# A change to a kernel

A Trainium2 kernel in raw Bass. Each change is traced through the code before it is run; then its result is given, and at the end why.

## The inputs

From the reference program:

~~~python
D_MODEL = 1024
BATCH = 1
SEQ = 256
DEPTH = 2
CHUNK = 64
D_MIX = D_MODEL
POOL_WINDOWS = (2, 4, 8, 16)
N_POOL_GROUPS = len(POOL_WINDOWS)
D_POOL = D_MIX // 4
POOL_GC = D_POOL // N_POOL_GROUPS
D_SGU = D_MIX // 2
SGU_HEADS = 4
SGU_HD = D_SGU // SGU_HEADS
SGU_BLOCK = 128
D_CONV = D_MIX - D_POOL - D_SGU
CONV_W = 3
D_IN = D_POOL + 2 * D_SGU + 3 * D_CONV
SPLITS = (D_POOL, D_POOL + D_SGU, D_POOL + 2 * D_SGU, D_POOL + 2 * D_SGU + D_CONV, D_POOL + 2 * D_SGU + 2 * D_CONV)
D_FF = (7 * D_MODEL) // 2
N_EXPERTS = 8
TOP_K = 2
N_DENSE = (DEPTH + 1) // 2
N_MOE = DEPTH // 2
EPS = 1e-6
Q_BLOCK = 128
D_MIX_2 = D_MODEL
N_HEADS = 8
QK_NOPE = 64
QK_ROPE = 32
QK_DIM = QK_NOPE + QK_ROPE
V_DIM = 64
Q_LORA = 384
KV_LORA = 256
ATTN_W = N_HEADS * V_DIM
CONV_W_2 = D_MIX_2 - ATTN_W
CONV_K = 31
D_FF_2 = 2816
ROPE_THETA = 10000.0
IN_COLS = Q_LORA + KV_LORA + QK_ROPE + 2 * CONV_W_2
_drawn_inputs = setup_inputs
def setup_inputs(seed=0):
    out = dict(first_inputs(seed))
    for name, value in second_inputs(seed + 1).items():
        if name != "x":
            out[name + "_2"] = value
    return out
def setup_inputs(seed=0):
    import zlib
    import numpy as np
    out = dict(_drawn_inputs(seed))
    spreads = {}
    factors = {'sgu_ln_b': 2.846,
     'router_b': 3.614,
     'ffn1_norm_2': 4.349,
     'mix_norm_2': 4.208,
     'q_latent_norm_2': 8.0,
     'kv_latent_norm_2': 8.0,
     'q_norm_2': 8.0,
     'k_norm_2': 8.0,
     'conv_ln_g_2': 4.111,
     'conv_ln_b_2': 4.411,
     'ffn2_norm_2': 5.109}
    for name, (base, spread) in spreads.items():
        noise = np.random.default_rng([zlib.crc32(name.encode()), seed]).standard_normal(out[name].shape)
        drawn = base * np.exp(spread * noise) if base else spread * noise
        out[name] = __import__('jax').numpy.asarray(drawn.astype(out[name].dtype))
    for name, factor in factors.items():
        out[name] = (out[name] * factor).astype(out[name].dtype)
    return out
~~~

## The kernel

This version passes the check below. Parts that the changes do not touch are left out, as marked.

~~~python
from contextlib import ExitStack
import numpy as np
import concourse.bass as bass
from concourse import mybir
F32 = mybir.dt.float32
F32R = mybir.dt.float32r
I32 = mybir.dt.int32
ACT = mybir.ActivationFunctionType
ALU = mybir.AluOpType
AX = mybir.AxisListType.X
P = 128
T = 256
TT = T // P
D = 1024
KD = D // P
F1 = 3584
F2 = 2816
FW = 256
NE = 8
PIECE = KD * FW
RING = 6
HRING = 3
# ... lines 23 to 25 left out
PAD = 16
# ... lines 27 to 36 left out
STEPS1 = F1 // FW
STEPS2 = F2 // FW
# ... lines 39 to 45 left out
MIX2_SIZES = (KD * FW,) * 6 + (KD * 160, 2 * D, 2 * NH * QK, NH * QK) + (2 * D,) * 4
# ... lines 47 to 52 left out
def plan():
    stages = []
    at = dict(B=0, S=0, M=0, W=0, F=0)
    def stage(kind, layer, pieces, steps=0, **more):
# ... lines 57 to 59 left out
        at["M"] += kind != "post"
        at["W"] += kind not in ("post", "moe")
        at["F"] += steps if kind in ("ffn1", "ffn2a", "ffn2b") else 0
    for l in range(2):
        stage("mix1", l, MIX1_PIECES)
        if l == 0:
            stage("ffn1", 0, 3 * STEPS1, STEPS1, n=STEPS1)
        else:
            stage("moe", 0, 3 * STEPS1 * NE, STEPS1 * NE, n=STEPS1)
    stage("post", 0, 0)
    for l in range(2):
        stage("ffn2a", l, 3 * STEPS2, STEPS2, n=STEPS2)
        stage("mix2", l, MIX2_PIECES)
# ... lines 73 to 75 left out
def build(nc, A, rope, out):
    stages = plan()
    with ExitStack() as ctx:
# ... lines 79 to 82 left out
        raw = sb("raw", [P, RING, PIECE])
        lo = nc.alloc_sbuf_tensor_at("lo", [P, RING, PIECE], F32R, offset=nc.sbuf_base - 4 * RING * PIECE)
        hi = sb("hi", [P, HRING, PIECE], F32R)
        x = sb("x", [P, TT, D])
        xn = sb("xn", [P, TT, D])
        xhl = sb("xhl", [P, KD, 2 * T], F32R)
        xh, xl = xhl[:, :, 0:T], xhl[:, :, T:2 * T]
# ... lines 90 to 99 left out
        before = sb("before", [P, P])
# ... lines 101 to 117 left out
        routw = sb("routw", [P, KD, NE])
        rwh = sb("rwh", [P, KD, NE], F32R)
        rwl = sb("rwl", [P, KD, NE], F32R)
# ... lines 121 to 164 left out
        apad = s1("apad", [P, 2, PAD + T])
        w2 = s1("w2", [P, 2, PAD + T])
        w4 = s1("w4", [P, 2, PAD + T])
        w8 = s1("w8", [P, 2, PAD + T])
        w16 = s1("w16", [P, 2, PAD + T])
# ... lines 170 to 188 left out
        xT = nc.alloc_sbuf_tensor_at("xT", [P, KD, T], F32, offset=base)
# ... lines 190 to 212 left out
        bank = [banks[:, i, :] for i in range(8)]
# ... lines 214 to 218 left out
        class Ring:
            def __init__(self, tag):
                self.raw_full = [sem(f"{tag}raw_full{s}") for s in range(RING)]
                self.hi_done = sem(f"{tag}hi_done")
                self.lo_done = sem(f"{tag}lo_done")
                self.multiplied = sem(f"{tag}multiplied")
# ... lines 225 to 239 left out
        main = Ring("")
# ... lines 241 to 259 left out
        xl_done = sem("xl_done")
# ... lines 261 to 274 left out
        def gain_of(st):
# ... lines 276 to 278 left out
            if st["kind"] == "moe":
                return A["norm2_g"][1]
            return A[{"mix1": "norm1_g", "ffn1": "norm2_g", "ffn2a": "ffn1_norm_2", "mix2": "mix_norm_2",
                      "ffn2b": "ffn2_norm_2"}[st["kind"]]][l]
        whole_at = [st["B"] + m for st in stages if st["kind"] == "mix2" for m in MIX2_WHOLE]
        def split_no(S, c):
            return c - sum(w < c for w in whole_at) if S is main else c
        def hslot(S, c):
            return split_no(S, c) % HRING
# ... lines 288 to 298 left out
        for st in real:
            put(3, ("gain", st["M"]), gain_of(st), KD)
        for p in posts[:2]:
            put(3, ("post", p["layer"]), gain_of(p), KD)
        for l in range(2):
            put(0, ("group", l), A["group_g"][l], KD)
            put(0, ("cw", l), A["conv_w"][l].rearrange("a c -> (a c)"), CW * 2)
            put(0, ("cb", l), A["conv_b_2"][l], 4)
            put(0, ("clg", l), A["conv_ln_g_2"][l], 4)
            put(0, ("clb", l), A["conv_ln_b_2"][l], 4)
            put(0, ("ql", l), A["q_latent_norm_2"][l], QL // P)
            put(0, ("kvl", l), A["kv_latent_norm_2"][l], KVL // P)
            put(0, ("sb", l), A["sgu_b"][l].rearrange("h i -> (h i)"), SH)
            put(1 + l, ("cw2", l), A["conv_w_2"][l].rearrange("a c -> (a c)"), CK * 4)
        def col(name, i, n=1):
            tile, at = where[name]
            return chan[:, tile, at + i:at + i + n]
        def after(st):
            return next((n for n in stages[st["Q"] + 1:] if n["kind"] != "post"), None)
        def weights_of(st):
            l = st["layer"]
            if st["kind"] == "ffn1":
                return A["ffn_w_gate"], A["ffn_w_up"], A["ffn_w_down"]
# ... lines 322 to 328 stand in the diff
        Y_BANKS = (4, 0, 1, 5)
        def by_group(s):
            return s[:, 8:14].rearrange("p (t g) -> p t g", t=2)
        def bank_end(c, n):
            return min(n, c // 2 * 2 + 2)
        def whole(b):
            return b[:, :].rearrange("p (s t) -> p s t", s=2)
        def both(b):
            return banks[:, b:b + 2, 0:T]
        def rbc_over(n):
            return rbc[:, :].unsqueeze(1).to_broadcast([P, n, T])
        def turned_h():
            return bank[TURNED_H][:, 0:2 * P].rearrange("p (s t) -> p s t", s=2)
        SPILL = dict(kind="moe", layer=0, n=STEPS1, B=RING, S=1)
        def sp_load(sp, S, c, i, src, n):
            if not isinstance(i, int) or c >= RING:
                sp.wait_ge(S.multiplied, c - RING + 1 + 6 * i)
            sp.dma_start(raw[:, c % RING, 0:n], src).then_inc(S.raw_full[c % RING], 16)
# ... lines 347 to 357 left out
        def sp_ffn(sp, S, st, wg, wu, wd, e=0):
# ... lines 359 to 376 left out
        def _(sp):
            for st in stages:
                k, l = st["kind"], st["layer"]
                if k == "mix1":
                    for m in range(MIX1_PIECES):
                        sp_load(sp, main, st["B"] + m, 0, A["mix1_pieces"][l, m], PIECE)
                elif k == "mix2":
# ... lines 384 to 388 left out
                elif k == "moe":
# ... lines 390 to 399 left out
                elif k in ("ffn1", "ffn2a", "ffn2b"):
# ... lines 401 to 406 left out
        def act_hi(act, S, c, i, n=PIECE):
            act.wait_ge(S.raw_full[c % RING], 16 * (c // RING + 1 + i))
            if not isinstance(i, int) or c >= HRING:
                act.wait_ge(S.multiplied, split_back(S, c, HRING) + 1 + 6 * i)
            nc.scalar.copy(hi[:, hslot(S, c), 0:n], raw[:, c % RING, 0:n]).then_inc(S.hi_done, 1)
        def act_silu(act, S, c, i, t):
            act.wait_ge(S.multiplied, c + 1 + 6 * i)
            act.wait_ge(S.hf_done, t)
            nc.scalar.activation(sg[:, 0, :], bank[GATE][:, 0:FW], ACT.Silu).then_inc(S.sg_done, 1)
        def act_round_h(act, S, c, i, t, turned0=0):
            act.wait_ge(S.multiplied, c + 1 + 6 * i)
# ... lines 418 to 428 left out
        def act_ffn(act, st):
            B, n, S0, F0 = st["B"], st["n"], st["S"], st["F"]
            def gate(j, c, i):
                act.wait_ge(main.multiplied, c + 1 + 6 * i)
# ... lines 433 to 437 left out
            def up(j, c, i):
                act.wait_ge(main.multiplied, c + 1 + 6 * i)
# ... lines 440 to 445 left out
            def step(j, m, q):
                gate(j, gate_at(B, m), q)
                up(j, gate_at(B, m) + 1, q)
                act.wait_ge(main.multiplied, rows_at(B, m - 1) + 1 + 6 * q)
# ... lines 450 to 455 left out
            if after(st):
# ... lines 457 to 459 left out
        def last_steps(act, st, step, round_h, gate, up):
            B, n = st["B"], st["n"]
            def of(j, m, q):
# ... lines 463 to 466 left out
                act.wait_ge(main.multiplied, gate_at(B, m) + 2)
                act.wait_ge(gsum_made, st["F"] + j + 1)
                nc.scalar.copy(part[:, :, :], banks[:, UP2:UP2 + 2, T:2 * T]).then_inc(part_done, 1)
                act.wait_ge(main.multiplied, rows_at(B, m - 1) + 1)
                round_h(j)
            return of
        def act_norm(act, st):
            M, post = st["M"], post_before(st)
            nc.scalar.preload_act_table(ACT.Sqrt)
            for k in range(KD):
                act.wait_ge(turned, 4 * M + k // 2 + 1)
                nc.scalar.activation(xh[:, k, :], bank[TURN[k // 2]][:, k % 2 * T:(k % 2 + 1) * T], ACT.Copy,
                                     scale=col(("gain", M), k)).then_inc(xh_done, 1)
            for t in range(TT):
                if M:
                    act.wait_ge(x_done, 4 * M)
# ... lines 483 to 486 left out
            if post:
                for t in range(TT):
                    act.wait_ge(ev("xg_done"), TT * post["layer"] + t + 1)
                    act.wait_ge(ssq_done, TT * M + t + 1)
# ... lines 491 to 494 left out
            act.wait_ge(var_done, M + 1)
# ... lines 496 to 507 left out
        def act_gathered(act, S, e, halves=(0, 1)):
            for b in halves:
                act.wait_ge(S.gathered, 4 * e + b + 1)
                nc.scalar.copy(xh[:, 4 * b:4 * b + 4, 0:P],
                               bank[4 + b][:, :].rearrange("p (k s) -> p k s", k=4)).then_inc(S.gh_done, 1)
        def act_experts(act, S, st):
# ... lines 514 to 520 left out
            def expert(e, last):
# ... lines 522 to 539 left out
                act.wait_ge(S.multiplied, B + 3 * n + 6 * i0)
# ... lines 541 to 552 left out
        def act_mix1(act, st):
# ... lines 554 to 556 left out
            act.wait_ge(main.multiplied, B + 4)
            act.wait_ge(rt_done, st["M"] + 1)
# ... lines 559 to 581 left out
            for i in range(2):
                act.wait_ge(main.multiplied, B + 7 + i)
# ... lines 584 to 590 left out
            turned_y(lambda k: xh[:, k, :], MIDDLE, 2)
            act_hi(act, main, B + 11, 0)
        def act_mix2(act, st):
# ... lines 594 to 596 left out
            act.wait_ge(xl_done, 8 * (st["M"] + 1))
            for k in range(KD):
                nc.scalar.activation(xT[:, k, :], bank[TURN[k // 2]][:, k % 2 * T:(k % 2 + 1) * T], ACT.Copy,
                                     scale=col(("gain", st["M"]), k)).then_inc(ev("xT_done"), 1)
# ... lines 601 to 614 left out
            act.wait_ge(main.multiplied, B + 5)
# ... lines 616 to 619 left out
            act.wait_ge(main.multiplied, B + 6)
# ... lines 621 to 625 left out
            act.wait_ge(main.multiplied, B + 7)
# ... lines 627 to 637 left out
            for n, (h, t) in enumerate(HALVES):
                if n < 3:
                    act.wait_ge(ev("qkv_mm"), 6 * l + n + 1)
                else:
                    act.wait_ge(main.multiplied, B + 8)
# ... lines 643 to 655 left out
            for n, (h, t) in enumerate(HALVES):
                if n < 3:
                    act.wait_ge(ev("qkv_mm"), 6 * l + 4 + n)
                else:
                    act.wait_ge(main.multiplied, B + 10)
# ... lines 661 to 693 left out
            for b in range(2):
                act.wait_ge(ev("cat_turned"), 4 * l + b + 1)
                nc.scalar.copy(xh[:, 2 * b:2 * b + 2, :], bank[b][:, :].rearrange(
# ... lines 697 to 700 left out
            for b in range(2):
# ... lines 702 to 707 left out
                nc.scalar.copy(xh[:, 4 + 2 * b:6 + 2 * b, :], acc[:, 2 * b:2 * b + 2, :]).then_inc(ev("cath_out"), 1)
            act_hi(act, main, B + 13, 0)
        @block.scalar
        def _(act):
# ... lines 712 to 717 left out
            for st in real:
# ... lines 719 to 722 left out
                if k == "mix1":
                    act_mix1(act, st)
                elif k == "mix2":
                    act_mix2(act, st)
                elif k == "moe":
# ... lines 728 to 742 left out
                        act.nop()
                    act.end_ifs()
                else:
                    act_ffn(act, st)
                if after(st) and k not in ("ffn1", "ffn2a", "ffn2b"):
                    act_ahead(act, after(st))
            act_last_norm(act)
        def pe_cols(pe, S, c, i, bk, w, free=()):
            pe.wait_ge(S.lo_done, split_no(S, c) + 1 + 6 * i)
            for s, v in free:
                pe.wait_ge(s, v)
            r, hr = c % RING, hslot(S, c)
            for s in range(2):
                o = bank[bk][:, s * w:(s + 1) * w]
                for k in range(KD):
                    a = k * FW + s * P
                    pe.matmul(o, hi[:, hr, a:a + P], xh[:, k, 0:w], start=(k == 0), stop=False)
# ... lines 760 to 765 stand in the diff
            for t in range(nt):
                o = bank[bk[t]][:, t * stride:t * stride + cn]
                for n, k in enumerate(ks):
                    wgt = slice(n * row + c0, n * row + c0 + cn)
                    tk = slice(t * P, t * P + P)
                    pe.matmul(o, xh[:, x0 + k, tk], hi[:, hr, wgt], start=(first and n == 0), stop=False)
                    pe.matmul(o, xh[:, x0 + k, tk], lo[:, r, wgt], start=False, stop=False)
                    mm = pe.matmul(o, xl[:, x0 + k, tk], hi[:, hr, wgt], start=False, stop=(last and n == len(ks) - 1))
            return mm
        def pe_cols2(pe, c, i, b, blocks=(0, 1)):
            r, hr = c % RING, hslot(main, c)
            for s in blocks:
                for k in range(KD):
                    a = k * FW + s * P
                    pe.matmul(bank[b + s][:, :], hi[:, hr, a:a + P], xhl[:, k, :], start=(k == 0), stop=False,
                              skip_group_check=True)
                    mm = pe.matmul(bank[b + s][:, 0:T], lo[:, r, a:a + P], xhl[:, k, 0:T], start=False,
                                   stop=(k == KD - 1), skip_group_check=True)
            return mm
        def pe_turn_x(pe, M, half):
            if M:
                pe.wait_ge(x_done, 4 * (M - 1) + 2 * half + 2)
            for k in range(4 * half, 4 * half + 4):
                for t in range(TT):
                    mm = pe.transpose(bank[TURN[k // 2]][:, k % 2 * T + t * P:k % 2 * T + t * P + P],
                                      x[:, t, k * P:k * P + P], ident[:, :])
                if k % 2:
                    mm.then_inc(turned, 1)
        def pe_last_rows(pe, st, c, ah, al):
            pe.wait_ge(main.lo_done, split_no(main, c) + 1)
            r, hr = c % RING, hslot(main, c)
            nxt = after(st)
            for n, (h, t) in enumerate(((0, 0), (0, 1), (1, 0), (1, 1))):
                if n == 3 and nxt:
                    pe_turn_x(pe, nxt["M"], 0)
                tk = slice(t * P, t * P + P)
                for s in range(2):
                    wgt = slice(s * D + h * 512, s * D + h * 512 + 512)
                    for a, w in ((ah, hi[:, hr]), (ah, lo[:, r]), (al, hi[:, hr])):
# ... lines 805 to 812 stand in the diff
            for t in range(TT):
                mm = pe.transpose(bank[R_BANK][:, t * P:t * P + P], rb[:, t, :], ident[:, :])
            mm.then_inc(rb_turned, 1)
        def pe_rows(pe, S, c, i, ah, al, nt, first=False, last=False):
            pe.wait_ge(S.lo_done, split_no(S, c) + 1 + 6 * i)
            r, hr = c % RING, hslot(S, c)
            for s in range(2):
                for t in range(nt):
                    tk = slice(t * P, t * P + P)
                    for h in range(2):
                        o = bank[DOWN[2 * t + h]][:, :]
                        wgt = slice(s * D + h * 512, s * D + h * 512 + 512)
                        pe.matmul(o, ah[:, s, tk], hi[:, hr, wgt], start=(first and s == 0), stop=False,
                                  skip_group_check=True)
                        pe.matmul(o, ah[:, s, tk], lo[:, r, wgt], start=False, stop=False, skip_group_check=True)
                    for h in range(2):
                        o = bank[DOWN[2 * t + h]][:, :]
                        wgt = slice(s * D + h * 512, s * D + h * 512 + 512)
                        mm = pe.matmul(o, al[:, s, tk], hi[:, hr, wgt], start=False, stop=(last and s == 1),
                                       skip_group_check=True)
            return mm.then_inc(S.multiplied, 1)
        def open_down(pe, nb):
            for b in range(nb):
                pe.matmul(bank[DOWN[b]][:, :], zeros[:, 0:P], zeros[:, :], start=True, stop=False,
                          skip_group_check=True)
        def pe_gate(pe, S, c, i, t):
            pe_by_token(pe, S, c, i, GATE, [(S.sg_done, t)]).then_inc(S.multiplied, 1)
        def pe_up(pe, S, c, i, t):
            pe_by_token(pe, S, c, i, UP, [(S.hf_done, t)]).then_inc(S.multiplied, 1)
        def pe_by_token(pe, S, c, i, bk, free):
            pe.wait_ge(S.lo_done, split_no(S, c) + 1 + 6 * i)
            for s, v in free:
                pe.wait_ge(s, v)
            return pe_toks(pe, S, c, (bk,), FW, nt=1)
# ... lines 847 to 856 left out
                pe_turn_h(pe, S, S0 + j - 1)
                pe_up(pe, S, gate_at(B, m) + 1, i0 + q, S0 + j)
                pe.wait_ge(S.hl_done, S0 + j)
                pe_rows(pe, S, rows_at(B, m - 1), i0 + q, hh, hl, 1)
            return step
        def pe_ffn(pe, st):
            B, n, S0, F0, M = st["B"], st["n"], st["S"], st["F"], st["M"]
            def step(j, m, q):
                g, u, d = gate_at(B, m), gate_at(B, m) + 1, rows_at(B, m - 1)
                pe.wait_ge(main.lo_done, split_no(main, g) + 1 + 6 * q)
                pe.wait_ge(gsum_made, F0 + j)
                pe_cols2(pe, g, q, GATE2).then_inc(main.multiplied, 1)
                pe.wait_ge(main.lo_done, split_no(main, u) + 1 + 6 * q)
                pe.wait_ge(usum_made, F0 + j)
                pe_cols2(pe, u, q, UP2).then_inc(main.multiplied, 1)
                pe.wait_ge(main.hl_done, S0 + j)
                pe_rows(pe, main, d, q, hh, hl, TT)
# ... lines 874 to 879 stand in the diff
                    pe.matmul(bank[GATE2 + s][:, :], hi[:, hr, a:a + P], xhl[:, k, :], start=(k == 0), stop=False,
                              skip_group_check=True)
                    mm = pe.matmul(bank[GATE2 + s][:, 0:T], lo[:, r, a:a + P], xhl[:, k, 0:T], start=False,
                                   stop=(k == KD - 1), skip_group_check=True)
            mm.then_inc(main.multiplied, 1)
            pe.wait_ge(main.lo_done, split_no(main, B + 1) + 1)
            pe_cols2(pe, B + 1, 0, UP2, (0,))
            pe_turn_r(pe, st)
            pe_cols2(pe, B + 1, 0, UP2, (1,)).then_inc(main.multiplied, 1)
            pe.wait_ge(rbc_done, sum(s["kind"] != "moe" for s in real[:M]) + 1)
            open_down(pe, 4)
            in_steps(pe, n, step)
            pe.wait_ge(main.hl_done, S0 + n)
            pe_last_rows(pe, st, B + 3 * n - 1, hh, hl)
        def pe_turn(pe, src, banks, chunks, signal):
            for k in chunks:
                for t in range(TT):
# ... lines 897 to 956 left out
                    pe_gather(pe, S, e + 1, S0 + n - 1)
                pe.wait_ge(S.hl_done, S0 + n)
                pe_rows(pe, S, B + 3 * n - 1, i0, hh, hl, 1, last=True)
                if not last:
                    begin(B + 3 * n, i0, e + 1)
                pe.wait_ge(S.yl_done, 2 * e + 2)
                if last:
                    for b in range(4):
                        spread(e, b)
                else:
                    step1(e + 1, before=e)
            begin(B, 0, 0)
            step1(0)
            with pe.Fori(0, NE - 1) as e:
                expert(e, False)
            expert(NE - 1, True)
        def pe_mix1(pe, st):
# ... lines 974 to 980 stand in the diff
                        pe.wait_ge(ev("y_raw"), 2 * l + 1)
                    pe.wait_ge(main.lo_done, split_no(main, n) + 1)
                    pe_toks(pe, main, n, (bk, bk), FW).then_inc(main.multiplied, 1)
                if m == 0:
                    pe_turn_r(pe, st)
                if m == 2:
                    pe.wait_ge(ev("pool_in"), l + 1)
                    pe.wait_ge(ev("poolw_in"), 64)
                    for t in range(TT):
                        for c in range(2):
                            mm = pe.matmul(bank[6][:, t * 256 + c * P:t * 256 + c * P + P], dT[:, c, t * P:t * P + P],
                                           poolw[:, l, c, :], start=True, stop=True)
                    mm.then_inc(ev("pool_out"), 1)
                if m == 3:
                    pe.wait_ge(ev("conv_in"), l + 1)
                    for t in range(TT):
                        for c in range(2):
# ... lines 998 to 1008 left out
                mm.then_inc(ev("sgu_out"), 1)
            pe.wait_ge(ev("yl_out"), 8 * l + 4)
            pe_rows(pe, main, B + 8, 0, yah[:, 0:2, :], yal[:, 0:2, :], TT, first=True)
            pe.wait_ge(ev("y_ready"), 2 * (l + 1))
            pe_turn(pe, y1, Y_BANKS, MIDDLE, ev("y_turned"))
            pe_rows(pe, main, B + 9, 0, yah[:, 2:4, :], yal[:, 2:4, :], TT)
            pe.wait_ge(ev("yl_out"), 8 * (l + 1))
            pe_rows(pe, main, B + 10, 0, xh[:, 2:4, :], xl[:, 2:4, :], TT)
            pe_last_rows(pe, st, B + 11, xh[:, 4:6, :], xl[:, 4:6, :])
        def pe_raw_wait(pe, c):
            pe.wait_ge(main.raw_full[c % RING], 16 * (c // RING + 1))
        def pe_whole_cols(pe, c, row, a0, n, out):
            for k in range(KD):
                mm = pe.matmul(out, raw[:, c % RING, k * row + a0:k * row + a0 + n], xT[:, k, :], start=(k == 0),
                               stop=(k == KD - 1))
            return mm
        def pe_mix2(pe, st):
            B, l = st["B"], st["layer"]
# ... lines 1027 to 1035 stand in the diff
                    mm = pe_whole_cols(pe, B + m, FW, s * P, P, bank[b][:, s * T:s * T + T])
                mm.then_inc(main.multiplied, 1)
            pe_raw_wait(pe, B + 6)
            pe_whole_cols(pe, B + 6, 160, 0, P, bank[7][:, 0:T])
            pe_whole_cols(pe, B + 6, 160, P, ROPE, bank[7][0:ROPE, T:2 * T]).then_inc(main.multiplied, 1)
            pe_raw_wait(pe, B + 7)
            pe.wait_ge(ev("lat_out"), 11 * l + 2)
            pe.wait_ge(ev("gate_out"), 8 * (l + 1))
            r = (B + 7) % RING
            for n, (h, t) in enumerate(HALVES):
                for k in range(2):
                    mm = pe.matmul(bank[KV_BANKS[t][h]][:, :], latT[:, 3 + k, t * P:t * P + P],
                                   raw[:, r, k * D + h * 512:k * D + h * 512 + 512], start=(k == 0), stop=(k == 1))
                mm.then_inc(ev("qkv_mm") if n < 3 else main.multiplied, 1)
                if n == 1:
                    pe.wait_ge(ev("lat_out"), 11 * (l + 1))
                    for g, cs in enumerate(((0, 1, 2), (3, 4))):
                        for u in range(TT):
# ... lines 1054 to 1065 left out
            for n, (h, t) in enumerate(HALVES):
                for k in range(3):
                    at = (k * NH * QK if k < 2 else 0) + h * 4 * QK
                    mm = pe.matmul(bank[Q_BANKS[t][h]][:, 0:4 * QK], latT[:, k, t * P:t * P + P],
                                   raw[:, (B + (8 if k < 2 else 9)) % RING, at:at + 4 * QK], start=(k == 0), stop=(k == 2))
                    if n == 3 and k >= 1:
                        mm.then_inc(main.multiplied, 1)
# ... lines 1073 to 1091 left out
            for i in range(NH + 2):
                if i < NH:
# ... lines 1094 to 1099 left out
                    pe.matmul(b[:, 0:P], qkT[0:QK, h, 0:P], qkT[0:QK, NH + h, 0:P], start=True, stop=False,
                              skip_group_check=True)
                    pe.matmul(b[:, 64:P], early[0:1, :], never[0:1, :], start=False, stop=True, skip_group_check=True)
                    pe.matmul(b[:, P:3 * P], qkT[0:QK, h, P:T], qkT[0:QK, NH + h, :], start=False, stop=False,
                              skip_group_check=True)
                    pe.matmul(b[:, P + 192:3 * P], early[0:1, :], never[0:1, :], start=False, stop=True,
                              skip_group_check=True).then_inc(ev("score_out"), 1)
# ... lines 1107 to 1132 left out
            pe_rows(pe, main, B + 10, 0, xh[:, 0:2, :], xl[:, 0:2, :], TT, first=True)
            pe.wait_ge(ev("c_ready"), l + 1)
            pe_turn(pe, xn, (None, None, 0, 1), range(4, 8), ev("cat_turned"))
            pe_rows(pe, main, B + 11, 0, xh[:, 2:4, :], xl[:, 2:4, :], TT)
            pe.wait_ge(ev("catl_out"), 4 * l + 4)
            pe_rows(pe, main, B + 12, 0, xh[:, 4:6, :], xl[:, 4:6, :], TT)
            pe_last_rows(pe, st, B + 13, xh[:, 6:8, :], xl[:, 6:8, :])
        def pe_router(pe):
            pe.wait_ge(ev("rwl_out"), 1)
            for t in range(TT):
                for k in range(KD):
                    for n, (a, b) in enumerate(((xh, rwh), (xh, rwl), (xl, rwh), (xl, rwl))):
                        mm = pe.matmul(bank[6][:, t * NE:t * NE + NE], a[:, k, t * P:t * P + P], b[:, k, :],
                                       start=(k == 0 and n == 0), stop=(k == KD - 1 and n == 3))
# ... lines 1147 to 1156 left out
            pe.wait_ge(ev("odd_rows_in"), 16 * len(staged[1::2]))
            for tile, n in enumerate(used):
                pe.transpose(bank[0][:, tile * P:tile * P + n], stage_rows[0:n, tile, :],
                             ident[0:n, 0:n]).then_inc(ev("chan_turned"), 1)
            pe.wait_ge(ev("ws_in"), 16)
            for l in range(2):
                for h in range(SH):
                    mm = pe.transpose(bank[(3, 1)[l]][:, h * P:h * P + P], stage_ws[:, l, h, :], ident[:, :])
                mm.then_inc(ev("ws_turned"), 1)
            pe.wait_ge(ev("const_pool"), N_POOL)
            pe.wait_ge(ev("const_vec"), N_VEC)
        @block.tensor
        def _(pe):
            pe.wait_ge(ev("ident_out"), 1)
            for t in range(TT):
                pe.wait_ge(x_loaded[t], 16)
            pe_turn_x(pe, 0, 0)
            pe_turn_x(pe, 0, 1)
# ... lines 1175 to 1181 stand in the diff
                elif k == "mix2":
                    pe_mix2(pe, st)
                elif k == "moe":
                    pe_router(pe)
                    pe.wait_ge(ev("h2l_out"), 2)
                    pe_experts(pe, main, st)
                    pe.wait_ge(ev("spill_known"), 1)
                    flag = pe.value_load(spill[0:1, 0:1])
                    with pe.If(flag > 0):
                        pe.wait_ge(main.added, 4 * NE + 1)
                        pe.wait_ge(ev("spill_set"), 1)
                        pe_experts(pe, again, SPILL)
                        pe.wait_ge(again.added, 4 * NE + 1)
# ... lines 1195 to 1201 stand in the diff
        def _(pool):
            g = nc.gpsimd
            n = 0
            def link(ins):
                nonlocal n
                n += 1
                ins.then_inc(pchain, 1)
                pool.wait_ge(pchain, n)
            def load_gain(q):
                pool.dma_start(gains[:, :], wide_gains[q].partition_broadcast(P)).then_inc(gain_in, 16)
            link(g.memset(ident[:], 0.0))
            g.affine_select(out=ident[:], in_=ident[:], compare_op=ALU.not_equal, fill=1.0, base=0,
                            pattern=[[-1, P]], channel_multiplier=1).then_inc(ev("ident_out"), 1)
            for tile, at, rows, ap in staged[1::2]:
                pool.dma_start(stage_rows[at:at + rows, tile, :], ap).then_inc(ev("odd_rows_in"), 16)
            pool.dma_start(stage_ws[:], A["sgu_w"].rearrange("l h i j -> i l h j")).then_inc(ev("ws_in"), 16)
            link(g.memset(ones[:], 1.0))
# ... lines 1219 to 1255 left out
        def _(dve):
            v = nc.vector
            count = [0]
            def note(ins):
                count[0] += 1
                ins.then_inc(chain, 1)
# ... lines 1262 to 1270 left out
            def lo_piece(S, c, i, n=PIECE):
                dve.wait_ge(S.hi_done, split_no(S, c) + 1 + 6 * i)
                v.tensor_tensor(lo[:, c % RING, 0:n], raw[:, c % RING, 0:n], hi[:, hslot(S, c), 0:n].bitcast(F32),
                                ALU.subtract).then_inc(S.lo_done, 1)
            def hidden(S, c, i, t):
                dve.wait_ge(S.sg_done, t + 1)
                dve.wait_ge(S.multiplied, c + 1 + 6 * i)
                dve.wait_ge(S.hl_done, t)
                v.tensor_tensor(hf[:, 0, :], sg[:, 0, :], bank[UP][:, 0:FW], ALU.mult).then_inc(S.hf_done, 1)
# ... lines 1280 to 1283 left out
            def step_of(S, st, e):
                B, S0, i0 = st["B"], st["S"] + st["n"] * e, st["n"] // 2 * e
                def step(j, m, q):
                    lo_piece(S, gate_at(B, m), i0 + q)
                    hidden(S, gate_at(B, m - 1) + 1, i0 + q, S0 + j - 1)
                    lo_piece(S, gate_at(B, m) + 1, i0 + q)
                    lo_piece(S, rows_at(B, m - 1), i0 + q)
                    rest_h(S, S0 + j - 1)
                return step
            def ffn(st):
                B, n, S0, F0 = st["B"], st["n"], st["S"], st["F"]
                def gate(j):
# ... lines 1296 to 1298 left out
                    v.tensor_tensor(gsum[:, :, :], gsum[:, :, :], rbc_over(2), ALU.mult).then_inc(gsum_done, 1)
                def scale(j):
                    dve.wait_ge(main.sg_done, S0 + j + 1)
                    v.tensor_tensor(sg[:, :, :], sg[:, :, :], rbc_over(2), ALU.mult).then_inc(sg_scaled, 1)
# ... lines 1303 to 1313 left out
                def step(j, m, q):
# ... lines 1315 to 1317 left out
                    lo_piece(main, c + 3, q)
                    scale(j)
                    up(j)
                    if not last or after(st):
                        lo_piece(main, c + 4, q)
                    rest(j)
                    if not last:
                        lo_piece(main, rows_at(B, m - 1) + 3, q)
                lo_piece(main, B + 2, 0)
                gate(0)
                lo_piece(main, B + 3, 0)
                scale(0)
                up(0)
                lo_piece(main, B + 4, 0)
                rest(0)
                in_steps(dve, n, step)
            def turned_rest_x(M, chunks):
                for k in chunks:
                    dve.wait_ge(xh_done, 8 * M + bank_end(k, KD))
                    v.scalar_tensor_tensor(xl[:, k, :], bank[TURN[k // 2]][:, k % 2 * T:(k % 2 + 1) * T],
                                           col(("gain", M), k), xh[:, k, :].bitcast(F32), ALU.mult,
                                           ALU.subtract).then_inc(xl_done, 1)
            def join(st, factor, end):
                nxt = after(st)
                for n, (h, t) in enumerate(((0, 0), (0, 1), (1, 0), (1, 1))):
                    if n == 3:
                        if nxt:
                            turned_rest_x(nxt["M"], range(4))
                        dve.wait_ge(main.multiplied, end)
# ... lines 1347 to 1351 left out
                if nxt:
                    turned_rest_x(nxt["M"], range(4, 8))
                    lo_piece(main, nxt["B"] + 1, 0)
            def norm(st):
                M, post = st["M"], post_before(st)
                if post:
                    dve.wait_ge(gain_in, 16 * (post["layer"] + 2))
                    dve.wait_ge(x_done, 4 * M)
                    for t in range(TT):
                        v.tensor_tensor(xn[:, t, :], x[:, t, :], gains[:, :], ALU.mult).then_inc(ev("xg_done"), 1)
                dve.wait_ge(ssq_done, TT * M + TT)
# ... lines 1363 to 1372 left out
                dve.wait_ge(std_done, M + 1)
# ... lines 1374 to 1379 left out
                if st["kind"] == "moe":
                    return
                n = sum(s["kind"] != "moe" for s in real[:M])
# ... lines 1383 to 1390 left out
                v.tensor_copy(rbc[:, :], bank[R_BANK][:, 0:T]).then_inc(rbc_done, 1)
                dve.wait_ge(rbc_done, n + 1)
            def last_norm():
                M = len(real)
                dve.wait_ge(ssq_done, TT * M + TT)
                v.tensor_scalar(var[:, 0:2], ssq[:, 0:2], 1.0 / D, EPS, ALU.mult, ALU.add).then_inc(var_done, 1)
                dve.wait_ge(std_done, M + 1)
                link(v.reciprocal(rstd[:, 0:2], std[:, 0:2]))
                dve.wait_ge(gain_in, 64)
                for t in range(TT):
                    v.scalar_tensor_tensor(x[:, t, :], x[:, t, :], rstd[:, t:t + 1], gains[:, :], ALU.mult,
                                           ALU.mult).then_inc(ev("out_ready"), 1)
            def turned_rest(dst, src, gain, high, signal):
                v.scalar_tensor_tensor(dst, src, gain, high.bitcast(F32), ALU.mult, ALU.subtract).then_inc(signal, 1)
            def mix1(st):
                B, l = st["B"], st["layer"]
                note(v.memset(apad[:, :, 0:PAD], 0.0))
                link(v.memset(zpad[:, :, 0:CW - 1], 0.0))
# ... lines 1409 to 1415 stand in the diff
                link(v.tensor_tensor(w2[:, :, 1:N], apad[:, :, 1:N], apad[:, :, 0:N - 1], ALU.add))
                link(v.tensor_tensor(w4[:, :, 3:N], w2[:, :, 3:N], w2[:, :, 1:N - 2], ALU.add))
                link(v.tensor_tensor(w8[:, 1, 7:N], w4[:, 1, 7:N], w4[:, 1, 3:N - 4], ALU.add))
                link(v.tensor_tensor(w16[:, 1, 15:N], w8[:, 1, 15:N], w8[:, 1, 7:N - 8], ALU.add))
                for g, wsum in enumerate((w2, w4, w8, w16)):
                    pr, c = slice(g % 2 * 64, g % 2 * 64 + 64), g // 2
                    note(v.tensor_tensor(dT[pr, c, :], wsum[pr, c, PAD:N], invc[pr, c, :], ALU.mult))
                settle()
                v.tensor_tensor(dT[:, :, :], dT[:, :, :], apad[:, :, PAD:N], ALU.subtract).then_inc(ev("pool_in"), 1)
                lo_piece(main, B + 4, 0)
                dve.wait_ge(main.multiplied, B + 3)
                link(v.tensor_tensor(gcT[:, :, :], bank[7][:, :].rearrange("p (c t) -> p c t", c=2),
                                     rbc2[:, :].unsqueeze(1).to_broadcast([P, 2, T]), ALU.mult))
                link(v.tensor_tensor(zpad[:, :, CW - 1:], gcT[:, :, :], bank[2][:, :].rearrange(
                    "p (c t) -> p c t", c=2), ALU.mult))
                for c in range(2):
                    note(v.tensor_scalar(zc[:, c, :], zpad[:, c, 0:T], col(("cw", l), c), None, ALU.mult))
                settle()
# ... lines 1434 to 1440 left out
                lo_piece(main, B + 5, 0)
# ... lines 1442 to 1453 left out
                lo_piece(main, B + 6, 0)
# ... lines 1455 to 1473 left out
                dve.wait_ge(main.multiplied, B + 6)
# ... lines 1475 to 1484 left out
                lo_piece(main, B + 7, 0)
# ... lines 1486 to 1499 left out
                lo_piece(main, B + 8, 0)
                lo_piece(main, B + 9, 0)
# ... lines 1502 to 1509 left out
                lo_piece(main, B + 10, 0)
                rest_y(lambda k: xl[:, k, :], lambda k: xh[:, k, :], MIDDLE, 4)
                lo_piece(main, B + 11, 0)
                lo_piece(main, B + MIX1_PIECES, 0)
# ... lines 1514 to 1574 left out
            def gathered_rest(S, e):
                for b in range(2):
                    dve.wait_ge(S.gathered, 4 * e + b + 3)
                    v.tensor_copy(xl[:, 4 * b:4 * b + 4, 0:P], bank[(6, 4)[b]][:, :].rearrange(
                        "p (k s) -> p k s", k=4)).then_inc(S.gl_done, 1)
            def experts(S, st, pass_):
# ... lines 1581 to 1583 left out
                if S is again:
                    lo_piece(S, B, 0)
                    lo_piece(S, B + 1, 0)
# ... lines 1587 to 1592 left out
                def expert(e, last):
# ... lines 1594 to 1604 left out
                    lo_piece(S, B + 3 * n - 1, i0)
                    if not last:
                        lo_piece(S, B + 3 * n, i0)
                    rest_h(S, S0 + n - 1)
                    if not last:
                        gathered_rest(S, e + 1)
                        lo_piece(S, B + 3 * n + 1, i0)
# ... lines 1612 to 1620 left out
                    lo_piece(S, gate_at(B, 1), i1)
                    hidden(S, B + 1, i1, S0 + n)
                    lo_piece(S, gate_at(B, 1) + 1, i1)
                    for b in range(3):
                        add(e, b)
                    lo_piece(S, rows_at(B, 0), i1)
# ... lines 1627 to 1631 left out
            def mix2(st):
# ... lines 1633 to 1637 left out
                lo_piece(main, B + 2, 0)
# ... lines 1639 to 1658 left out
                def gated(c):
                    dve.wait_ge(main.multiplied, B + c + 1)
# ... lines 1661 to 1669 left out
                lo_piece(main, B + 3, 0)
# ... lines 1671 to 1759 left out
                for h in range(NH):
# ... lines 1761 to 1768 left out
                    if h in (2, 4):
                        lo_piece(main, B + 10 + (h == 4), 0)
# ... lines 1771 to 1780 left out
                def cat_rest(b, src, to):
                    v.tensor_tensor(xl[:, to:to + 2, :], src, xh[:, to:to + 2, :].bitcast(F32),
# ... lines 1783 to 1800 left out
                lo_piece(main, B + 12, 0)
# ... lines 1802 to 1804 left out
                lo_piece(main, B + 13, 0)
                lo_piece(main, B + MIX2_PIECES, 0)
                join(st, 1.0, B + MIX2_PIECES)
            def constants():
                v.memset(zeros[:].bitcast(F32), 0.0).then_inc(ev("const_vec"), 1)
                for s, n in ((again.hi_done, RING), (again.lo_done, RING), (again.multiplied, RING),
# ... lines 1811 to 1813 left out
                for s in range(RING):
# ... lines 1815 to 1829 left out
                for st in real:
                    if post_before(st):
                        a, b = col(("gain", st["M"]), 0, KD), col(("post", post_before(st)["layer"]), 0, KD)
# ... lines 1833 to 1840 left out
            for s in range(2):
                lo_piece(main, s, 0)
            constants()
            turned_rest_x(0, range(KD))
            for st in real:
                k = st["kind"]
                norm(st)
                if k == "mix1":
                    mix1(st)
                elif k == "mix2":
                    mix2(st)
                elif k == "moe":
                    router(st)
                    experts(main, st, 0)
                    flag = dve.value_load(spill[0:1, 0:1])
                    with dve.If(flag > 0):
                        experts(again, SPILL, 1)
                        dve.nop()
                    dve.end_ifs()
                    mark(x_done, 4)
                    turned_rest_x(st["M"] + 1, range(KD))
                    lo_piece(main, after(st)["B"], 0)
                    lo_piece(main, after(st)["B"] + 1, 0)
                else:
                    ffn(st)
                    join(st, 1.0 if k == "ffn1" else 0.5, st["B"] + 3 * st["n"])
            last_norm()
N_SMALL = 8
N_POOL = 4
N_VEC = 2
NAMES = [
    "x", "norm1_g", "w_in", "pool_w", "pool_scale", "sgu_ln_g", "sgu_ln_b", "sgu_w", "sgu_b", "conv_w", "group_g",
    "w_out", "norm2_g", "ffn_w_gate", "ffn_w_up", "ffn_w_down", "router_w", "router_b", "moe_w_gate", "moe_w_up",
    "moe_w_down", "final_g", "ffn1_norm_2", "ffn1_w_gate_2", "ffn1_w_up_2", "ffn1_w_down_2", "mix_norm_2",
    "w_in_2", "q_latent_norm_2", "w_uq_2", "kv_latent_norm_2", "w_ukv_2", "q_norm_2", "k_norm_2", "conv_w_2",
    "conv_b_2", "conv_ln_g_2", "conv_ln_b_2", "w_out_2", "ffn2_norm_2", "ffn2_w_gate_2", "ffn2_w_up_2",
    "ffn2_w_down_2", "post_norm_2",
]
def by_cols(w, c0, n):
    return w[:, c0:c0 + n].reshape(-1, P, n).transpose(1, 0, 2).reshape(P, -1)
def by_picks(w, cols):
    return by_cols(np.concatenate([w[:, c:c + n] for c, n in cols], axis=1), 0, sum(n for _, n in cols))
def by_rows(w, r0, n):
    return w[r0:r0 + n].reshape(-1, P, w.shape[1]).transpose(1, 0, 2).reshape(P, -1)
def gate_pieces(w):
    return np.stack([by_cols(w, c, FW) for c in range(0, w.shape[1], FW)])
def down_pieces(w):
    return np.stack([by_rows(w, r, FW) for r in range(0, w.shape[0], FW)])
def laid_out(inputs):
    a = {name: np.asarray(inputs[name]) for name in NAMES}
    mix1 = [[by_cols(a["w_in"][l], c, FW) for c in MIX1_COLS] + [by_rows(a["w_out"][l], r, FW) for r in MIX1_ROWS]
            for l in range(2)]
    mix2 = [[by_picks(a["w_in_2"][l], cols) for cols in MIX2_COLS]
            + [by_rows(a["w_ukv_2"][l], 0, 256), by_rows(a["w_uq_2"][l], 0, 256), by_rows(a["w_uq_2"][l], 256, 128)]
            + [by_rows(a["w_out_2"][l], r, FW) for r in range(0, D, FW)] for l in range(2)]
    a["mix1_pieces"] = np.stack([np.stack(p) for p in mix1])
    a["mix2_pieces"] = np.stack([np.concatenate([p.reshape(-1) for p in ps]) for ps in mix2])
# ... lines 1898 to 1918 left out
~~~

## The check

Each version is built for the chip and then run in the instruction-level simulator with its race detector on. The run must end, and the outputs must be finite and agree with the reference within bounds. A version can fail by a data race, a semaphore race, a deadlock, NaN or inf, wrong values, a read of memory that it has not written, or a refusal by the build. The simulator fills memory that was never written with NaN and refuses most reads of bytes that still belong to an earlier tile. The race detector takes semaphore waits and drains, with what follows from them, as order. Queue order serves between TensorE's matmuls and transposes, except in the row-tile case below; on another engine it does not order a compute instruction's write after an earlier compute instruction's read, whatever the distance. It also counts as data races, when nothing orders them, two engines on one PSUM bank and 32-partition quadrant, reads included; two matmuls from different row tiles of one tiling mode into one bank and quadrant; and two Pool instructions in which different Q7 cores both read or both write the same 16 partitions, the cores being counted from each operand's start partition. A wait on an engine's compute instruction covers its earlier compute instructions. Most reads of SBUF or PSUM bytes last written under another tensor's name are refused, padding included.

## Change 1, to the kernel above

~~~diff
--- before.py
+++ after.py
@@ -322,7 +322,7 @@
             w = "ffn1" if st["kind"] == "ffn2a" else "ffn2"
             return A[f"{w}_w_gate_2"][l], A[f"{w}_w_up_2"][l], A[f"{w}_w_down_2"][l]
         HALVES = ((0, 0), (0, 1), (1, 0), (1, 1))
-        MIX1_BANKS = (6, 7, 2, 3, 0, 1, 6, 7)
+        MIX1_BANKS = (1, 7, 2, 3, 0, 1, 6, 7)
         EDGES, MIDDLE = (0, 1, 6, 7), (2, 3, 4, 5)
         KV_BANKS = ((0, 2), (1, 3))
         Q_BANKS = ((4, 6), (5, 7))
@@ -760,6 +760,21 @@
                     pe.matmul(o, hi[:, hr, a:a + P], xl[:, k, 0:w], start=False, stop=False)
                     mm = pe.matmul(o, lo[:, r, a:a + P], xh[:, k, 0:w], start=False, stop=(k == KD - 1))
             return mm
+        def pe_cols_first(pe, st, c, bk):
+            M, r, hr = st["M"], c % RING, hslot(main, c)
+            pe.wait_ge(main.lo_done, split_no(main, c) + 1)
+            for k in range(KD):
+                if k == 2 and M:
+                    pe_turn_x(pe, M, 1)
+                pe.wait_ge(xl_done, 8 * M + k + 1)
+                for s in range(2):
+                    o, a = bank[bk][:, s * T:(s + 1) * T], k * FW + s * P
+                    pe.matmul(o, hi[:, hr, a:a + P], xh[:, k, :], start=(k == 0 and s == 0), stop=False,
+                              skip_group_check=True)
+                    pe.matmul(o, hi[:, hr, a:a + P], xl[:, k, :], start=False, stop=False, skip_group_check=True)
+                    mm = pe.matmul(o, lo[:, r, a:a + P], xh[:, k, :], start=False, stop=(k == KD - 1),
+                                   skip_group_check=True)
+            return mm
         def pe_toks(pe, S, c, bk, cn, ks=range(KD), x0=0, out0=0, stride=256, first=True, last=True, c0=0, row=None,
                     nt=TT):
             r, hr, row = c % RING, hslot(S, c), row or cn
@@ -805,8 +820,6 @@
                         mm = pe.matmul(bank[DOWN[2 * t + h]][:, :], a[:, s, tk], w[:, wgt], start=False,
                                        stop=(s == 1 and a is al), skip_group_check=True)
                 mm.then_inc(down_part if n < 3 else main.multiplied, 1)
-            if nxt:
-                pe_turn_x(pe, nxt["M"], 1)
         def pe_turn_r(pe, st):
             n = sum(s["kind"] != "moe" for s in real[:st["M"]])
             pe.wait_ge(rb_done, n + 1)
@@ -874,6 +887,8 @@
             pe.wait_ge(main.lo_done, split_no(main, B) + 1)
             r, hr = B % RING, hslot(main, B)
             for k in range(KD):
+                if k == 2:
+                    pe_turn_x(pe, M, 1)
                 pe.wait_ge(xl_done, 8 * M + k + 1)
                 for s in range(2):
                     a = k * FW + s * P
@@ -974,7 +989,9 @@
             B, l = st["B"], st["layer"]
             for m in range(8):
                 n, bk = B + m, MIX1_BANKS[m]
-                if m < 3:
+                if m == 0:
+                    pe_cols_first(pe, st, n, bk).then_inc(main.multiplied, 1)
+                elif m < 3:
                     pe_cols(pe, main, n, 0, bk, T).then_inc(main.multiplied, 1)
                 else:
                     if m == 6:
@@ -1027,9 +1044,11 @@
             for m in range(4):
                 if m == 2:
                     pe.wait_ge(ev("xT_done"), 8 * (l + 1))
-                pe_cols(pe, main, B + m, 0, m, T).then_inc(main.multiplied, 1)
                 if m == 0:
+                    pe_cols_first(pe, st, B, 0).then_inc(main.multiplied, 1)
                     pe_turn_r(pe, st)
+                else:
+                    pe_cols(pe, main, B + m, 0, m, T).then_inc(main.multiplied, 1)
             for m, b in ((4, 4), (5, 6)):
                 pe_raw_wait(pe, B + m)
                 for s in range(2):
@@ -1175,7 +1194,8 @@
             pe_constants(pe)
             for st in real:
                 k = st["kind"]
-                if k in ("mix1", "mix2", "moe"):
+                if k == "moe":
+                    pe_turn_x(pe, st["M"], 1)
                     pe.wait_ge(xl_done, 8 * (st["M"] + 1))
                 if k == "mix1":
                     pe_mix1(pe, st)
@@ -1195,7 +1215,6 @@
                         pe.nop()
                     pe.end_ifs()
                     pe_turn_x(pe, st["M"] + 1, 0)
-                    pe_turn_x(pe, st["M"] + 1, 1)
                 else:
                     pe_ffn(pe, st)
         @block.gpsimd
@@ -1409,7 +1428,7 @@
                 lo_piece(main, B + 2, 0)
                 lo_piece(main, B + 3, 0)
                 dve.wait_ge(main.multiplied, B + 1)
-                note(v.tensor_tensor(apad[:, :, PAD:], bank[6][:, :].rearrange("p (c t) -> p c t", c=2), rbc_over(2),
+                note(v.tensor_tensor(apad[:, :, PAD:], bank[1][:, :].rearrange("p (c t) -> p c t", c=2), rbc_over(2),
                                      ALU.mult))
                 link(v.tensor_tensor(rbc2[:, :], rbc[:, :], rbc[:, :], ALU.mult))
                 N = PAD + T
~~~

### Trace

1. The diff, in order.
 - `MIX1_BANKS[0]` goes from 6 to 1 (PSUM banks 1 and 6).
 - New `pe_cols_first`: one bank, two 256-column halves, k outermost. It waits on `lo_done` and then on `xl_done` per k, with half 1 of `pe_turn_x` placed at k == 2.
 - `pe_last_rows`: the trailing `pe_turn_x(pe, nxt["M"], 1)` is removed.
 - `pe_ffn`: half 1 is placed at k == 2 of the first gate piece.
 - `pe_mix1`: m == 0 uses `pe_cols_first`.
 - `pe_mix2`: m == 0 uses `pe_cols_first` in bank 0.
 - Tensor block: the whole wait `xl_done >= 8 * (M + 1)` is kept for moe alone, with half 1 issued before it.
 - Tensor block, after moe: `pe_turn_x(pe, st["M"] + 1, 1)` is removed.
 - DVE `mix1`: the `apad` source goes from bank 6 to bank 1.

2. Bank 1. Does it clash with TURN, DOWN or R_BANK, whose definitions are left out? In mix2 the ACT copies into `xT` read TURN banks after all `xl_done`, while m = 0 and 1 write banks 0 and 1 before the `xT_done` wait, so a correct TURN holds neither. In `pe_mix1`, `pe_turn(pe, y1, Y_BANKS, MIDDLE, ...)` uses banks 0 and 1 while the DOWN sums are open, so DOWN holds neither. In mix2, m = 1 writes bank 1 after a `lo_done` for B+1 that DVE signals in `join`, ahead of the `rbc` copy out of R_BANK, so R_BANK is not 1 either. These deductions rest on the starting version passing its check. The apad read moves to bank 1 in the same diff, so it reads the right bank.

3. Reuse of bank 1 inside mix1. Piece m = 5 writes bank 1 again. It waits `lo_done` for B+5, and DVE reaches `lo_piece(main, B + 5, 0)` after the `apad` read, so that wait covers the read. Bank 6 is next written by the pool matmuls behind `pool_in`, which follows all the `xl` reads. For M = 0, `pe_constants` transposes into banks 1 and 3, and the readers of `ws` are in left-out lines; `const_pool` and `const_vec` are waited on, but no more can be read from the printed lines.

4. Arithmetic and accumulate bits in `pe_cols_first`. Only k = 0, s = 0 has `start=True`. The Trainium skill's PSUM page says that flag clears the bits of the whole 2 KiB bank over the written quadrants, and that a later matmul without it overwrites where the bit is clear. So s = 1 at k = 0 overwrites columns 256 to 511, and every later term adds. The terms are hi·xh, hi·xl and lo·xh, as in `pe_cols`; the early `stop` on s = 0 does nothing to s = 1. Values hold.

5. Does the read of `xh` lose its order? `xl_done` of k follows `dve.wait_ge(xh_done, 8 * M + bank_end(k, KD))`, so the per-k wait covers both operands. For M = 0, both halves are turned before `pe_constants`, and `if k == 2 and M` skips the call.

6. Stage order after a `join` stage, for example ffn1 (M = 1) to mix1 (M = 2). PE in `pe_last_rows` at n = 3 turns half 0 and finishes the last group. PE then needs `lo_done` for the new B. DVE does that piece before `join`: in ffn through `lo_piece(main, c + 4, q)`, in mix1 through `lo_piece(main, B + MIX1_PIECES, 0)`, in mix2 through `lo_piece(main, B + MIX2_PIECES, 0)`. PE then needs `xl_done` 17 and 18 for k = 0 and 1. DVE supplies 17 to 20 by `turned_rest_x(nxt["M"], range(4))`, ahead of its wait on the last `multiplied`. PE at k = 2 turns half 1 after `x_done` 8, DVE goes on with chunks 4 to 7, and only then does `lo_piece` for B+1. No cycle here.

7. mix1 of layer 1 to moe (M = 3). Half 0 comes in `pe_last_rows`, and half 1 directly before `pe.wait_ge(xl_done, 8 * (st["M"] + 1))`. The turn waits only on `x_done` 12. No cycle.

8. moe (M = 3) to ffn2a layer 0 (M = 4), the case with no `join`. Pieces run 12, 42, 12, 336, so B of ffn2a is 402; no mix2 whole pieces precede it, so `split_no` is 402. Is `lo_done` 403 reachable before half 1 is turned? The PE sequence is now:
 - `pe_turn_x(pe, st["M"] + 1, 0)` raises `turned` to 18.
 - `pe_ffn` meets `pe.wait_ge(main.lo_done, split_no(main, B) + 1)`, that is 403.
 - Only then comes the k loop, and at k == 2 `pe_turn_x(pe, M, 1)`, which raises `turned` to 19 and 20.

9. The DVE sequence after the experts is untouched by the diff:
 - `mark(x_done, 4)`
 - `turned_rest_x(st["M"] + 1, range(KD))`, all eight chunks.
 - `lo_piece(main, after(st)["B"], 0)`, which is piece 402.
 Chunks 0 to 3 wait `xh_done` 34 and 36. Chunk 4 waits `xh_done >= 8*4 + bank_end(4, 8)` = 38.

10. ACT in `act_norm` waits `turned >= 4 * M + k // 2 + 1`; for k = 4 that is 19. With only half 0 issued `turned` stays at 18, so `xh_done` stays at 36 and DVE stops at chunk 4.

11. Could 403 be met otherwise? `lo_done` goes up once per `lo_piece` on `main`. Pieces 0 to 401 give 402, and piece 402 is the 403rd. The spill pass raises `again.lo_done`, a different semaphore. The printed `experts` has no piece for the next stage in main, and the explicit two pieces after the turn are the ones meant for it. ACT's early hi copies do not raise `lo_done`.

12. So PE waits for `lo_done` 403 from DVE, DVE waits for `xh_done` 38 from ACT, and ACT waits for `turned` 19 from PE, each ahead of the instruction that would release the next. Before the diff, PE issued half 1 before entering `pe_ffn`, which opened the chain. The loop does not depend on timing.

13. Remaining places. ffn2a to mix2 and mix2 to ffn2b go through `join` and behave as in step 6. After ffn2b the next mix or ffn stage does too; the last stage has no `nxt`. GATE2 in `pe_ffn` was already written from `xl_done` of k = 0 onward while later TURN banks were still read, so it lies outside TURN and the new transposes do not touch it.

14. Weighing. The bank change, the accumulate flags and the `join` stages close. The hand-over from moe to ffn2a closes a three-engine cycle on every schedule. The unseen `ws` readers of bank 1 are the only earlier open point, and no printed line makes them a fault. The forecast is that the run stops after the mixture-of-experts stage.

Verdict before the run: it deadlocks (chance of passing: 3 in 100).

### Result

The version deadlocked.

~~~text
DeadlockException: Deadlock detected!
simulate(): machine quiescent with 19 timeline(s) still parked — deadlock:
  core 0 I-10617: parked on SemWait { wait: SyncWait { sync_type: semaphore, id: 193, ant_name: Some("xg_done"), wait_mode: sem_ge_imm, wait_value: Some(2), wait_reg: None }, receive_overhead_ns: 8 }
  core 0 I-12023: parked on SemWait { wait: SyncWait { sync_type: semaphore, id: 166, ant_name: Some("xh_done"), wait_mode: sem_ge_imm, wait_value: Some(38), wait_reg: None }, receive_overhead_ns: 7 }
  core 0 I-2058: parked on SemWait { wait: SyncWait { sync_type: semaphore, id: 165, ant_name: Some("turned"), wait_mode: sem_ge_imm, wait_value: Some(19), wait_reg: None }, receive_overhead_ns: 8 }
[cut]
~~~

## Trying a fix

Step 12 found this cycle: turned 19 is ACT's wait and xh_done 38 is DVE's, while PE's wait for lo_done 403 lies in the cut part. DVE must round piece 402 before chunk 4, as it does before every join; moving that line keeps PE's late half 1.

~~~diff
--- before.py
+++ after.py
@@ -1878,6 +1878,6 @@
                     dve.end_ifs()
                     mark(x_done, 4)
+                    lo_piece(main, after(st)["B"], 0)
                     turned_rest_x(st["M"] + 1, range(KD))
-                    lo_piece(main, after(st)["B"], 0)
                     lo_piece(main, after(st)["B"] + 1, 0)
                 else:
~~~

Piece 402 needs only the hi copy, which ACT likely makes in act_ahead, before act_norm waits for turned. So lo_done 403 arrives, PE passes chunks 0 and 1, turns half 1, and turned 19 and 20 release ACT and DVE. No count changes. The open risk is a bank conflict in the later stages, which the deadlock kept from running, or an unseen reader of bank 1; the printed bank order speaks against both. Chance of passing: 86 in 100.

The patched version passed the check.

The run confirms that the joined stages and mixture-of-experts hand-over finish in the simulator; the patched version was not run on a chip. The patch cures the cycle and keeps the change; chunks 0 to 3 now follow piece 402, which could also stand before chunk 4. "DVE must round piece 402" is loose: ACT rounds, DVE subtracts. `act_ahead` was a guess at left-out lines, and no printed bank order rules out an unseen reader of bank 1.

## Why change 1 failed

The rule is that an engine must not hold back work behind a wait whose release needs that work; it follows from each engine running its own waits in order. In the kernel before the change `pe_turn_x(pe, st["M"] + 1, 1)` ran before `pe_ffn`, so the DVE order was harmless. A chip would hang too: the Trainium skill's page on debugging hangs lists unsatisfiable semaphore waits as a cause. Not run on a chip.

The trace in hindsight. Steps 8 to 12 decided it, and they hold on a recount. Step 11 leaned partly on left-out lines of `experts`; the deadlock agrees with it. Step 8's B assumes that the left-out lines of `plan` add up the pieces. Step 6 leaned on the left-out definition of `c` in ffn. Steps 2 and 13 inferred TURN, DOWN and R_BANK from code that passes.

The patched version keeps the bank 1 change, so step 3's open point about `pe_constants` raises no complaint in the simulator. It also runs the joined stages of steps 6, 7 and 13 to the end.

To carry over. When a producer's work is moved behind one of its own waits, follow every path into the new place and check that the engine raising that wait does so before it needs the moved work. Here the `join` stages issued the piece first, and the hand-over after moe did not.
